# A change to a kernel

A Trainium2 kernel in raw Bass. Each change is traced through the code before it is run; then its result is given, and at the end why.

## The inputs

From the reference program:

~~~python
D_MODEL = 1024
BATCH = 1
SEQ = 512
DEPTH = 1
HEAD_DIM = 64
A_HEADS = 8
A_KV = 2
A_GROUP = A_HEADS // A_KV
A_WINDOW = 128
B_HEADS = 8
B_KV = 2
B_GROUP = B_HEADS // B_KV
CMP_LEN = 32
CMP_STRIDE = 16
CMP_HIDDEN = 256
SLC_LEN = 64
SLC_TOPK = 16
B_WINDOW = 512
Q_BLOCK = 128
REL_BUCKETS = 32
REL_MAX_EXACT = 16
REL_MAX_DIST = 128
PEER_HEADS = 8
PEER_KEYS = 128
PEER_EXPERTS = PEER_KEYS * PEER_KEYS
PEER_QDIM = 256
PEER_HALF = PEER_QDIM // 2
PEER_TOPK = 16
PEER_CHUNK = 128
PLE_DIM = 256
EPS = 1e-6
A_QW = A_HEADS * HEAD_DIM
A_KVW = A_KV * HEAD_DIM
B_QW = B_HEADS * HEAD_DIM
B_KVW = B_KV * HEAD_DIM
IN_SPLIT_SIZES = (A_QW, A_KVW, A_KVW, B_QW, B_KVW, B_KVW, B_KVW, B_KVW, B_KVW, B_KVW, 3 * B_HEADS, 2 * D_MODEL)
IN_COLS = sum(IN_SPLIT_SIZES)
kernel_name = "hybrid_swa_nsa_peer_block"
_drawn_inputs = setup_inputs
def setup_inputs(seed: int = 0) -> dict:
    key = jax.random.key(seed)
    ks = jax.random.split(key, 32)
    f32 = jnp.float32
    def nrm(k, shape, scale):
        return jax.random.normal(k, shape, f32) * scale
    L, D = DEPTH, D_MODEL
    return {
        'x': nrm(ks[0], (BATCH, SEQ, D), 1.0),
        'p': nrm(ks[1], (DEPTH, BATCH, SEQ, PLE_DIM), 1.0),
        'g_mix': 1.0 + nrm(ks[2], (L, D), 0.05),
        'w_in': nrm(ks[3], (L, D, IN_COLS), D ** -0.5),
        'a_sink': nrm(ks[4], (L, A_KV, A_GROUP), 0.5),
        'rel_bias': nrm(ks[5], (REL_BUCKETS, A_HEADS + B_HEADS), 0.5),
        'cmp_pos': nrm(ks[6], (L, CMP_LEN, HEAD_DIM), 0.1),
        'cmp_k_w1': nrm(ks[7], (L, CMP_LEN * HEAD_DIM, CMP_HIDDEN), (CMP_LEN * HEAD_DIM) ** -0.5),
        'cmp_k_w2': nrm(ks[8], (L, CMP_HIDDEN, HEAD_DIM), CMP_HIDDEN ** -0.5),
        'cmp_v_w1': nrm(ks[9], (L, CMP_LEN * HEAD_DIM, CMP_HIDDEN), (CMP_LEN * HEAD_DIM) ** -0.5),
        'cmp_v_w2': nrm(ks[10], (L, CMP_HIDDEN, HEAD_DIM), CMP_HIDDEN ** -0.5),
        'w_up_a': nrm(ks[11], (L, A_QW, D), A_QW ** -0.5),
        'w_up_b': nrm(ks[12], (L, B_QW, D), B_QW ** -0.5),
        'w_o': nrm(ks[13], (L, D, D), D ** -0.5),
        'g_ffn': 1.0 + nrm(ks[14], (L, D), 0.05),
        'peer_wq': nrm(ks[15], (L, D, PEER_HEADS * PEER_QDIM), D ** -0.5),
        'peer_k1': nrm(ks[16], (L, PEER_KEYS, PEER_HALF), PEER_HALF ** -0.5),
        'peer_k2': nrm(ks[17], (L, PEER_KEYS, PEER_HALF), PEER_HALF ** -0.5),
        'peer_u': nrm(ks[18], (L, PEER_EXPERTS, D), D ** -0.5),
        'peer_v': nrm(ks[19], (L, PEER_EXPERTS, D), 0.5),
        'g_ple': 1.0 + nrm(ks[20], (L, D), 0.05),
        'w_ple_gate': nrm(ks[21], (L, D, D), D ** -0.5),
        'w_ple': nrm(ks[22], (L, PLE_DIM, D), PLE_DIM ** -0.5),
        'g_final': 1.0 + nrm(ks[23], (D,), 0.05),
    }
def setup_inputs(seed=0):
    import zlib
    import numpy as np
    out = dict(_drawn_inputs(seed))
    spreads = {}
    factors = {'a_sink': 6.374, 'g_ple': 6.548}
    for name, (base, spread) in spreads.items():
        noise = np.random.default_rng([zlib.crc32(name.encode()), seed]).standard_normal(out[name].shape)
        drawn = base * np.exp(spread * noise) if base else spread * noise
        out[name] = __import__('jax').numpy.asarray(drawn.astype(out[name].dtype))
    for name, factor in factors.items():
        out[name] = (out[name] * factor).astype(out[name].dtype)
    return out
~~~

## The kernel

This version passes the check below. Parts that the changes do not touch are left out, as marked.

~~~python
import math
from contextlib import ExitStack
import numpy as np
import concourse.bass as bass
from concourse import mybir
D = 1024
S = 512
P = 128
TILES = S // P
KC = D // P
HALF = 512
DH = 64
# ... lines 13 to 16 left out
CMP_LEN, CMP_STRIDE, CMP_HID = 32, 16, 256
NCMP = S // CMP_STRIDE - CMP_LEN // CMP_STRIDE + 1
LPAIR = CMP_LEN // 2
PK = 128
PH = 8
TK = 16
COLS = PH * TK
PLE = 256
EPS = 1e-6
NEG = -1e30
# ... lines 27 to 53 left out
SLOTS = 8
NG = 2
DT = (TILES - NG) * P
CHUNKS = PK
SRING = 4
WGRP = 4
# ... lines 60 to 67 stand in the diff
DOT_OF_STEP = [-(-TOP_SPAN * s // TOP_UNITS) + 2 for s in range(TOP_UNITS)]
CHAINS = 6
LATE = 4
HT = 2 * P
# ... lines 72 to 85 left out
def build(nc, a, out):
    f32, i32, u32 = mybir.dt.float32, mybir.dt.int32, mybir.dt.uint32
    ALU, ACT, AX = mybir.AluOpType, mybir.ActivationFunctionType, mybir.AxisListType
    V, T, A, G = nc.vector, nc.tensor, nc.scalar, nc.gpsimd
    ctx = ExitStack()
    with ctx:
        def sb(name, shape, dt=f32):
            return ctx.enter_context(nc.sbuf_tensor(name, shape, dt))
        def sem(name):
            return ctx.enter_context(nc.semaphore(name))
        ident = sb("ident", [P, P])
        iota = sb("iota", [P, P])
        small = sb("small", [P, 8 + 8 + CMP_LEN + 8 + 256 + 256])
        gmix, gple = small[:, 0:8], small[:, 8:16]
        posT = small[:, 16:48]
        sink = small[:, 48:56]
        w2 = small[:, 56:312].rearrange("p (v h d) -> p v h d", v=2, h=2)
        pkeys = small[:, 312:568].rearrange("p (h n) -> p h n", h=2)
        eidx = sb("eidx", [P, NG * COLS], i32)
        gate = sb("gate", [P, NG * COLS])
        stat = sb("stat", [P, 64])
        dots = sb("dots", [P, NG, COLS])
        wts = sb("wts", [P, NG, COLS])
        relb = sb("relb", [BUCKETS + 1, 2 * HEADS])
        epsc = sb("epsc", [P, 1])
        candno = sb("candno", [P, NCAND])
        late_gelu = sb("late_gelu", [P, LATE, DT])
        ARENA = 50176
        ar = sb("arena", [P, ARENA])
        def place(start, shape, dt=None):
            n = int(np.prod(shape))
            assert start + n <= ARENA, (start, shape)
            v = ar[:, start:start + n]
            if dt is not None:
                v = v.bitcast(dt)
            if len(shape) == 2:
                v = v.rearrange("p (a b) -> p a b", a=shape[0])
            if len(shape) == 3:
                v = v.rearrange("p (a b c) -> p a b c", a=shape[0], b=shape[1])
            return v, start + n
# ... lines 126 to 132 left out
        assert end == ARENA
        early, _ = place(SL, [TILES, D])
        slots = [place(SL + i * D, [D])[0] for i in range(SLOTS - 2)] + [xs[:, t, :] for t in range(NG, TILES)]
# ... lines 136 to 143 stand in the diff
        at = 0
        hT, at = place(at, [KC, S])
# ... lines 146 to 167 left out
        mixed, _ = place(0, [CHUNKS, DT])
# ... lines 169 to 195 left out
        h2T1, h2e = place(H2, [KC, HT])
        assert h2e == SL
        tops, ra = place(120 * DT - 1808, [PH, TK])
        posu, ra = place(ra, [PH, TK], u32)
        posf, ra = place(ra, [PH, TK])
        esel, ra = place(ra, [PH, TK])
        gdif, ra = place(ra, [TILES, COLS])
        gsum, ra = place(ra, [PH])
        grec, ra = place(ra, [PH])
        first, ra = place(ra, [2, COLS])
# ... lines 206 to 215 stand in the diff
        gfin, ta = place(ta, [D])
        tT, ta = place(ta, [2, KC, P])
        tsig, ta = place(ta, [2, D])
        tjunk, ta = place(ta, [D])
        assert ta <= 68 * DT
        hot, hot_end = place(cme, [S + P])
        assert hot_end <= SL
        hot = hot[0:BUCKETS + 1, :]
        psum = ctx.enter_context(nc.psum_tensor("psum", [P, 8, HALF], f32))
# ... lines 225 to 237 stand in the diff
        consts_loaded = sem("consts_loaded")
        rel_loaded = sem("rel_loaded")
# ... lines 240 to 265 left out
        dve_step = sem("dve_step")
# ... lines 267 to 288 left out
        matches_found = sem("matches_found")
        matches_numbered = sem("matches_numbered")
# ... lines 291 to 296 stand in the diff
        rows_back = sem("rows_back")
        stream_loaded = [sem(f"stream_loaded{i}") for i in range(SRING)]
        split_ready = sem("split_ready")
        dense_gates_ready = sem("dense_gates_ready")
        picks_turned = sem("picks_turned")
        picks_out = sem("picks_out")
        dense_scores = sem("dense_scores")
        dense_gelu = sem("dense_gelu")
        hot1_ready = sem("hot1_ready")
        hot2_apart = sem("hot2_apart")
        hot2_gated = sem("hot2_gated")
        mix_made = sem("mix_made")
        mix_applied = sem("mix_applied")
        mix_copied = sem("mix_copied")
# ... lines 311 to 330 left out
        SWA, SLC, WIN, CMP = range(4)
# ... lines 332 to 398 left out
        def _(sp):
            for t in range(TILES):
                sp.dma_start(xs[:, t, :], a["x"][t * P:(t + 1) * P, :]).then_inc(x_loaded[t], 16)
            sp.dma_start(small[:, :], a["small"]).then_inc(consts_loaded, 16)
            sp.dma_start(relb[0:BUCKETS, :], a["rel_bias"]).then_inc(rel_loaded, 16)
            sp.dma_start(hot[:, :], a["hot"]).then_inc(rel_loaded, 16)
            for b in range(NBLK):
# ... lines 406 to 420 left out
                if b == B_WQ0 + RING:
                    sp.wait_ge(wo_added, 2 * NG)
                    for t in range(NG):
                        sp.dma_start(xdram[t, :, :], xs[:, t, :]).then_inc(rows_stashed, 16)
                if b == B_WQ1 + RING - 1:
                    sp.wait_ge(wo_added, 2 * TILES)
                    for t in range(NG, TILES):
                        sp.dma_start(xdram[t, :, :], xs[:, t, :]).then_inc(rows_stashed, 16)
            for i in range(2 * CHUNKS):
# ... lines 430 to 435 left out
                if i == CHUNKS + SRING - 1:
                    sp.wait_ge(mix_made, WG)
                    for t in range(NG):
                        sp.dma_start(xs[:, t, :], xdram[t, :, :]).then_inc(rows_back, 16)
                if i == CHUNKS + FIRST_TAIL:
                    sp.wait_ge(row_used, low_slots)
# ... lines 442 to 464 left out
        def _(pool):
            G.memset(epsc[:, :], EPS).then_inc(pool_consts_set, 1)
            G.iota(iota[:, :], pattern=[[1, P]], base=0, channel_multiplier=0,
                   allow_small_or_imprecise_dtypes=True).then_inc(pool_consts_set, 1)
            G.memset(ident[:, :], 0.0).then_inc(pool_consts_set, 1)
            G.memset(cmask, 0.0).then_inc(pool_consts_set, 1)
            pool.wait_ge(pool_consts_set, 4)
            G.affine_select(out=ident[:, :], in_=ident[:, :], compare_op=ALU.not_equal, fill=1.0, base=0,
                            pattern=[[-1, P]], channel_multiplier=1).then_inc(pool_consts_set, 1)
            G.affine_select(out=cmask, in_=cmask, compare_op=ALU.is_ge, fill=NEG, base=-(CMP_LEN - 1),
                            pattern=[[P, TILES], [-CMP_STRIDE, NCMP]], channel_multiplier=1).then_inc(pool_consts_set, 1)
            for i, (n, rh, br) in enumerate(BATCH):
                w = NCMP if br == CMP else P * len(key_tiles(n, br))
                pool.wait_ge(scale_ready, i + 1)
                for r in range(REP):
# ... lines 480 to 487 stand in the diff
                    pool.wait_ge(experts_known, 1)
                if n == 4 * 8:
                    pool.wait_ge(experts_known, 2)
                if n == COLS // 2:
                    pool.wait_ge(experts_known, 3)
                if n == COLS:
                    pool.wait_ge(experts_known, 4)
# ... lines 495 to 507 stand in the diff
                    pool.wait_ge(experts_known, 3)
                if t == 2:
# ... lines 510 to 513 left out
                G.tensor_copy(idxf, idxu[t % 2]).then_inc(numbers_step, 1)
                pool.wait_ge(numbers_step, steps + 1)
                i4 = idxf.rearrange("p (h s) k -> p h s k", s=2)
                G.tensor_scalar(i4[:, :, 0, :], i4[:, :, 0, :], float(PK), None, ALU.mult).then_inc(numbers_step, 1)
                pool.wait_ge(numbers_step, steps + 2)
                off = 0
                for a0, na, b0, b1 in LOW_RUNS + HIGH_RUNS:
                    nb = b1 - b0
                    d = cidx[:, :, off:off + na * nb].rearrange("p h (x y) -> p h x y", x=na)
                    last = G.tensor_tensor(d, i4[:, :, 0, a0:a0 + na].unsqueeze(3).broadcast_to([P, PH, na, nb]),
                                           i4[:, :, 1, b0:b1].unsqueeze(2).broadcast_to([P, PH, na, nb]), ALU.add)
                    off += na * nb
                last.then_inc(numbers_made, 1)
            def number_matches(t, c):
                h0, h1, k0, n = chain(c)
                eq = matches(t, c)
                pool.wait_ge(numbers_made, t)
                pool.wait_ge(matches_found, CHAINS * (t - 1) + c + 1)
# ... lines 532 to 545 stand in the diff
                        apply_late(FIRST_MIX + step - 1)
                        if step == WG:
                            for c in range(FIRST_MIX + WG, CHUNKS):
                                apply_late(c)
                for t in range(1, TILES):
                    step = FIRST_STEP[t]
                    after_low, after_high = [DOT_OF_STEP[step + x] + SLOTS for x in (2, 3)]
                    if n == (SLOTS - 1 if t == 1 else DOT_OF_STEP[step - 1] + SLOTS):
# ... lines 554 to 559 left out
        def _(act):
            nac = [0]
            def after(ins):
                nac[0] += 1
                ins.then_inc(act_step, 1)
                act.wait_ge(act_step, nac[0])
# ... lines 566 to 568 left out
            def first_root(t):
                A.activation(stat[:, 4 + t:5 + t], stat[:, t:t + 1], ACT.Sqrt, scale=1.0 / D,
                             bias=epsc[:, :]).then_inc(rms_ready, 1)
# ... lines 572 to 582 left out
            for k in range(KC):
                act.wait_ge(rows_turned, k + 1)
                A.activation(hT[:, k, :], ps[k][:, :], ACT.Copy, scale=gmix[:, k:k + 1]).then_inc(hT_ready, 1)
            for j in range(11):
                act.wait_ge(proj_ready, j + 1)
                q = j < 4 or 5 <= j < 9
                A.activation(qk[:, j, :], ps[j % 8], ACT.Copy, scale=SCALE if q else 1.0).then_inc(proj_out, 1)
            for t in range(TILES):
                act.wait_ge(proj_ready, ZT + t + 1)
                A.activation(vn[:, t, :], ps[(ZT + t) % 8][:, 0:NAT_COLS], ACT.Copy).then_inc(proj_out, 1)
# ... lines 593 to 601 left out
            def pt_evac(i):
                n, rh, br = BATCH[i]
                rowsn = NCMP if br == CMP else P
                for q in range(PAIRS[i], PAIRS[i + 1]):
                    if q % 2 == 0:
# ... lines 607 to 609 left out
                        A.activation(pts[0:rowsn, q % 4, :], ps[5 + q % 2][0:rowsn, :], ACT.Copy).then_inc(turned_out_act, 1)
            for i in range(len(BATCH) + 2):
                if i >= 2:
                    pt_evac(i - 2)
                if i < len(BATCH):
# ... lines 615 to 619 left out
                    for r in range(REP):
                        last = A.activation(sw[:, i % 3, r, 0:w], sw[:, i % 3, r, 0:w], ACT.Exp,
                                            bias=nm[:, i, r:r + 1], accum_out=den[:, i, r:r + 1])
# ... lines 623 to 632 left out
            def peer_norm(t0, t1):
                for t in range(t0, t1):
                    act.wait_ge(wo_added, 2 * t + 2)
                    norm_rows(t, 8, hn)
                    A.activation(stat[:, 12 + t:13 + t], stat[:, 8 + t:9 + t], ACT.Sqrt, scale=1.0 / D,
                                 bias=epsc[:, :]).then_inc(rms_ready, 1)
            def turned_evac(h2T, h):
                for b in range(4):
                    act.wait_ge(rows_turned, KC + 4 * h + b + 1)
                    A.activation(h2T[:, 2 * b:2 * b + 2, :], ps[4 * h + b].rearrange("p (a b) -> p a b", a=2),
                                 ACT.Copy).then_inc(hT_ready, 1)
            def query_evac(h, p):
                act.wait_ge(query_ready, PH * h + p + 1)
                A.activation(qT[:, 2 * p:2 * p + 2, :], ps[4 + p % 2].rearrange("p (a b) -> p a b", a=2),
                             ACT.Copy).then_inc(query_out, 1)
            def score_evac(h, p):
                act.wait_ge(keyscores_ready, PH * h + p + 1)
                for t in range(2):
                    A.activation(s12[2 * h + t][:, 2 * p:2 * p + 2, :],
                                 ps[6 + p % 2][:, t * 2 * PK:(t + 1) * 2 * PK].rearrange("p (a b) -> p a b", a=2),
                                 ACT.Copy).then_inc(keyscores_out, 1)
# ... lines 654 to 659 left out
            def gate_exp(t):
                act.wait_ge(gate_args_ready, t + 1)
                A.activation(gdif[:, t, :], gdif[:, t, :], ACT.Exp).then_inc(gate_exps_ready, 1)
            def tail_norm(o):
                t = ORDER[o]
                act.wait_ge(sum_out, o + 1)
                A.activation(tjunk, xs[:, t, :], ACT.Square, accum_out=stat[:, 16 + t:17 + t]).then_inc(tail_rms, 1)
                act.wait_ge(tail_rms, 2 * o + 1)
                A.activation(stat[:, 32 + t:33 + t], stat[:, 16 + t:17 + t], ACT.Sqrt, scale=1.0 / D, bias=epsc[:, :]).then_inc(tail_rms, 1)
            def tail_gate(o):
                t = ORDER[o]
                act.wait_ge(tail_rrms, o + 1)
                for c in range(2):
                    act.wait_ge(tail_gate_made, 2 * o + c + 1)
                    A.activation(tsig[:, o % 2, c * HALF:(c + 1) * HALF], ps[TURN_BANK[o] + c], ACT.Sigmoid,
                                 scale=stat[:, 36 + t:37 + t]).then_inc(tail_gate_ready, 1)
            def tail_last_norm(o):
                t = ORDER[o]
                act.wait_ge(tail_added, o + 1)
                A.activation(tjunk, xs[:, t, :], ACT.Square, accum_out=stat[:, 20 + t:21 + t]).then_inc(final_rms, 1)
                act.wait_ge(final_rms, 2 * o + 1)
                A.activation(stat[:, 40 + t:41 + t], stat[:, 20 + t:21 + t], ACT.Sqrt, scale=1.0 / D, bias=epsc[:, :]).then_inc(final_rms, 1)
            def tail_last_in_halves():
# ... lines 683 to 685 left out
                for c in range(2):
                    half = slice(c * HALF, (c + 1) * HALF)
                    act.wait_ge(tail_gate_made, 2 * o + c + 1)
                    A.activation(tsig[:, o % 2, half], ps[TURN_BANK[o] + c], ACT.Sigmoid,
                                 scale=stat[:, 36 + t:37 + t]).then_inc(tail_gate_ready, 1)
# ... lines 691 to 693 left out
                    A.activation(tjunk[:, half], xs[:, t, half], ACT.Square,
                                 accum_out=stat[:, 48 + c:49 + c]).then_inc(final_rms, 1)
                    act.wait_ge(final_rms, 2 * o + 2 * c + 1)
                    if c == 0:
                        A.activation(stat[:, 50:51], stat[:, 48:49], ACT.Identity, scale=1.0 / D,
                                     bias=epsc[:, :]).then_inc(final_rms, 1)
                    else:
                        A.activation(stat[:, 40 + t:41 + t], stat[:, 49:50], ACT.Sqrt, scale=1.0 / D,
                                     bias=stat[:, 50:51]).then_inc(final_rms, 1)
# ... lines 703 to 706 left out
            for t in range(NG):
                act.wait_ge(rows_normed, TILES + NG)
                A.activation(dot_rows[t], hn[t], ACT.Copy).then_inc(dot_rows_ready, 1)
            turned_evac(h2T1, 1)
            heads_evac(1)
# ... lines 712 to 729 stand in the diff
                act.wait_ge(mix_made, g + 1)
                A.activation(mixed[:, c0:CHUNKS, WGRP * g:WGRP * (g + 1)],
                             mix_bank(g).rearrange("p (j c) -> p c j", j=WGRP)[:, c0:CHUNKS, :],
                             ACT.Copy).then_inc(mix_copied, 1)
            def part_hots(g):
                if g >= 2:
                    act.wait_ge(mix_made, g - 1)
                for j in range(WGRP):
                    tok = WGRP * g + j
                    last = A.activation(hot2[:, g % 2, j, :], iota[:, :], ACT.Abs, scale=-1.0,
                                        bias=pickT[:, 1, tok:tok + 1])
                last.then_inc(hot2_apart, 1)
            def gate_hots(g):
# ... lines 743 to 756 stand in the diff
                    act.wait_ge(picks_out, 3)
                g = c - FIRST_MIX
                if 1 <= g <= WG:
                    copy_mix(g - 1)
                if 0 <= g + 1 < WG:
                    if g == -1:
# ... lines 763 to 770 stand in the diff
                    gate_exp(3)
                if c == FIRST_MIX + 8:
# ... lines 773 to 787 left out
        def _(dve):
            ndv = [0]
            def after(ins):
                ndv[0] += 1
                ins.then_inc(dve_step, 1)
                dve.wait_ge(dve_step, ndv[0])
            V.memset(relb[BUCKETS:BUCKETS + 1, :], NEG).then_inc(mask_row_set, 1)
            def first_square(t):
                dve.wait_ge(x_loaded[t], 16)
                V.tensor_tensor_reduce(out=early[:, t, :], in0=xs[:, t, :], in1=xs[:, t, :], scale=1.0, scalar=0.0,
                                       op0=ALU.mult, op1=ALU.add, accum_out=stat[:, t:t + 1]).then_inc(squares_ready, 1)
            def first_norm(t):
                dve.wait_ge(rms_ready, t + 1)
                after(V.reciprocal(stat[:, 24 + t:25 + t], stat[:, 4 + t:5 + t]))
                V.tensor_scalar(early[:, t, :], xs[:, t, :], stat[:, 24 + t:25 + t], None, ALU.mult).then_inc(rows_normed, 1)
# ... lines 803 to 819 left out
            for kv in range(2):
                j = 11 + kv
                dve.wait_ge(proj_ready, j + 1)
                for g in range(GROUPS):
                    src = ps[j % 8][g * DH:(g + 1) * DH, :]
                    for par in range(2):
# ... lines 826 to 828 left out
                        V.tensor_tensor(cm[par * DH:(par + 1) * DH, kv, :, g * NCMP:(g + 1) * NCMP], v, pos,
                                        ALU.add).then_inc(windows_ready, 1)
# ... lines 831 to 840 left out
            def scores(i):
# ... lines 842 to 855 left out
                for j in range(4):
# ... lines 857 to 859 left out
                    bias = (biasA if br == SWA else biasB)[:, h, w - 1::-1]
                    dve.wait_ge(scores_ready, 4 * i + j + 1)
                    V.tensor_tensor_reduce(out=sw[:, i % 3, u, 0:w], in0=ps[j][:, 0:w], in1=bias,
                                           scale=1.0, scalar=sink[:, h:h + 1] if br == SWA else NEG,
# ... lines 864 to 866 left out
                if br == SWA:
                    after(ins)
                    ins = V.tensor_tensor(by_group(esk[:, i, :]), heads_of(sink, rh), by_group(nm[:, i, :]), ALU.add)
# ... lines 870 to 999 left out
            def number_experts(t, h0, h1, k0, n):
                nh = h1 - h0
                eq = scratch(t)[:, 0:nh * 8 * n].rearrange("p (h k c) -> p h k c", h=nh, k=8)
                shape = [P, nh, 8, n]
# ... lines 1004 to 1007 left out
            def find_matches(t, c):
                h0, h1, k0, n = chain(c)
                shape = [P, h1 - h0, 8, n]
# ... lines 1011 to 1047 left out
            def tail_turned(o):
                for c in range(2):
                    dve.wait_ge(tail_turned_pe, 2 * o + c + 1)
                    V.tensor_tensor(tT[:, o % 2, 4 * c:4 * c + 4, :], ps[TURN_BANK[o] + c].rearrange("p (a b) -> p a b", a=4),
                                    gple[:, 4 * c:4 * c + 4].unsqueeze(2).broadcast_to([P, 4, P]), ALU.mult).then_inc(tail_lhs_ready, 1)
            def tail_add(o):
# ... lines 1054 to 1060 left out
                V.tensor_tensor(xs[:, t, :], xs[:, t, :], tsig[:, o % 2, :], ALU.add).then_inc(tail_added, 1)
            def tail_out(o):
# ... lines 1063 to 1065 left out
                V.scalar_tensor_tensor(xs[:, t, :], xs[:, t, :], stat[:, 44 + t:45 + t], gfin,
                                       ALU.mult, ALU.mult).then_inc(tile_done, 1)
            def add_in_halves():
# ... lines 1069 to 1071 left out
                for c in range(2):
# ... lines 1073 to 1075 left out
                    V.tensor_tensor(xs[:, t, half], xs[:, t, half], tsig[:, o % 2, half], ALU.add).then_inc(tail_added, 1)
            def out_in_halves():
# ... lines 1078 to 1081 left out
                for c in range(2):
                    half = slice(c * HALF, (c + 1) * HALF)
                    V.scalar_tensor_tensor(xs[:, t, half], xs[:, t, half], stat[:, 44 + t:45 + t], gfin[:, half],
                                           ALU.mult, ALU.mult).then_inc(tile_done, 1)
            def add_dense(t):
# ... lines 1087 to 1089 left out
                else:
                    dve.wait_ge(values_made, CHUNKS)
# ... lines 1092 to 1110 left out
            add_mixer(2)
            add_mixer(3)
            peer_norm(2, 4)
# ... lines 1114 to 1120 stand in the diff
                                       scale=1.0, scalar=0.0, op0=ALU.mult, op1=ALU.add,
                                       accum_out=dots[:, t, col:col + 1]).then_inc(row_used, 1)
            def weigh(t):
                dve.wait_ge(gelu_ready, t + 1)
                V.tensor_tensor(wts[:, t, :], dots[:, t, :], gate[:, t * COLS:(t + 1) * COLS],
                                ALU.mult).then_inc(weights_ready, 1)
# ... lines 1127 to 1133 stand in the diff
                if k == 0:
                    V.tensor_scalar(early_sum, row_slot(n), w, None, ALU.mult).then_inc(row_used, 1)
# ... lines 1136 to 1142 stand in the diff
                dve.wait_ge(row_gathered[n % SLOTS], 16 * (n // SLOTS + 1))
                if k == k0 + 1:
                    V.tensor_scalar(odd, row, w, None, ALU.mult).then_inc(row_used, 1)
                    return
                to = odd if (k - k0) % 2 else xs[:, t, :] if t else early_sum
# ... lines 1148 to 1154 stand in the diff
                V.tensor_tensor(xs[:, t, :], xs[:, t, :], odd, ALU.add).then_inc(sum_out, 1)
            def apply_mix(g):
                c0 = first_copied(g)
                dve.wait_ge(mix_copied, g + 1)
                dve.wait_ge(dense_gelu, c0)
                at = mixed[:, 0:c0, WGRP * g:WGRP * (g + 1)]
                V.tensor_tensor(at, at, mix_bank(g).rearrange("p (j c) -> p c j", j=WGRP)[:, 0:c0, :],
                                ALU.mult).then_inc(mix_applied, 1)
            def later_top(t, step):
# ... lines 1164 to 1174 left out
                if step == 4:
                    for c in range(3, CHAINS):
                        sum_matches(t, c)
                    if t < NG:
                        publish(t, 0, PH, 0, TK)
                    else:
                        split(t)
# ... lines 1182 to 1187 stand in the diff
            dve.wait_ge(dot_rows_ready, NG)
            dve.wait_ge(rows_turned, KC + 8)
            for k in range(EARLY_DOTS):
                dot(*divmod(k, COLS))
                step, off = divmod((k - 2) * TOP_UNITS, TOP_SPAN)
# ... lines 1193 to 1203 left out
                    gates(0)
                    gates(1)
# ... lines 1206 to 1231 stand in the diff
            weigh(1)
            dve.wait_ge(sum_out, 1)
            for k in range(COLS):
# ... lines 1235 to 1238 left out
                    tail_turned(0)
                if k == 84:
# ... lines 1241 to 1255 stand in the diff
                if k == 122:
                    tail_out(1)
# ... lines 1258 to 1265 left out
        def _(pe):
# ... lines 1267 to 1530 left out
            def turn_picks():
                pe.wait_ge(split_ready, 2)
                pe.wait_ge(dense_gates_ready, 2)
                for t in range(2):
                    T.transpose(ps[4][:, t * P:(t + 1) * P], first[:, t, :], ident[:, :])
                for t in range(2):
                    last = T.transpose(ps[4][:, DT + t * P:DT + (t + 1) * P], second[:, t, :], ident[:, :])
                last.then_inc(picks_turned, 1)
# ... lines 1539 to 1551 stand in the diff
                last.then_inc(mix_made, 1)
            for c in range(CHUNKS):
                if c == TURN_AT:
                    turn_picks()
                u = next_block(c)
                if c < 2:
                    pe.wait_ge(keyscores_out, 4 * PH - 2 + 2 * c)
# ... lines 1559 to 1572 stand in the diff
                    last = T.matmul(ps[VALUE_BANK[t] + h], mixed[:, c, t * P:(t + 1) * P],
                                    stream[:, c % SRING, h * HALF:(h + 1) * HALF],
                                    start=(c == 0), stop=(c == CHUNKS - 1))
                return last
            for c in range(CHUNKS - SRING):
# ... lines 1578 to 1584 left out
                values(c, 1).then_inc(values_made, 1)
# ... lines 1586 to 1589 left out
            for c in range(CHUNKS - SRING, CHUNKS):
                values(c, 1).then_inc(values_made, 1)
# ... lines 1592 to 1601 left out
def lay_out(i):
# ... lines 1603 to 1631 left out
    small = np.concatenate([
# ... lines 1633 to 1666 left out
~~~

## The check

Each version is built for the chip and then run in the instruction-level simulator with its race detector on. The run must end, and the outputs must be finite and agree with the reference within bounds. A version can fail by a data race, a semaphore race, a deadlock, NaN or inf, wrong values, a read of memory that it has not written, or a refusal by the build. The simulator fills memory that was never written with NaN and refuses most reads of bytes that still belong to an earlier tile. The race detector takes semaphore waits and drains, with what follows from them, as order. Queue order serves between TensorE's matmuls and transposes, except in the row-tile case below; on another engine it does not order a compute instruction's write after an earlier compute instruction's read, whatever the distance. It also counts as data races, when nothing orders them, two engines on one PSUM bank and 32-partition quadrant, reads included; two matmuls from different row tiles of one tiling mode into one bank and quadrant; and two Pool instructions in which different Q7 cores both read or both write the same 16 partitions, the cores being counted from each operand's start partition. A wait on an engine's compute instruction covers its earlier compute instructions. Most reads of SBUF or PSUM bytes last written under another tensor's name are refused, padding included.

## Change 1, to the kernel above

~~~diff
--- before.py
+++ after.py
@@ -60,8 +60,15 @@
 WG = DT // WGRP
 FIRST_MIX = 62
 TURN_AT = 60
-EARLY_DOTS = 134
-STEP_ROWS = (2, 2, 3)
+EARLY_DOTS = 136
+STEP_ROWS = (2, 2, 2, 2, 3)
+MID = 16
+MID_PARTS = P // MID
+MID_AT = 176
+MID_GELU = FIRST_MIX + 30
+MID_BACK = FIRST_MIX + 36
+DN = DT - MID
+MID_FIRST = DN // WGRP
 TOP_UNITS = 23
 TOP_SPAN = 119
 FIRST_STEP = {1: 0, 2: 13, 3: 18}
@@ -136,8 +143,11 @@
         assert SL + (SLOTS - 2) * D <= XS
         def rows_taken(step):
             return EARLY_DOTS + sum(STEP_ROWS[s % len(STEP_ROWS)] for s in range(step))
-        early_sums = rows_taken(WG + 1) - NG * COLS
-        low_slots = NG * COLS + -(-early_sums // SLOTS) * SLOTS
+        u_rows = NG * COLS + MID
+        early_sums = rows_taken(WG + 1) - u_rows
+        low_slots = u_rows + -(-early_sums // SLOTS) * SLOTS
+        def u_row(i):
+            return i if i < MID_AT else i + MID
         vslots = slots[:SLOTS - 2] + [place(H2 + i * D, [D])[0] for i in range(2)]
         def row_slot(n):
             return (slots if n < low_slots else vslots)[n % SLOTS]
@@ -206,10 +216,21 @@
         second, ra = place(ra, [2, COLS])
         gateD, ra = place(ra, [2, COLS])
         assert ra == 120 * DT
+        mid_h, rm = place(120 * DT - 1808, [D])
+        mid_pick, rm = place(rm, [2, P])
+        mid_sel, rm = place(rm, [2, MID])
+        mid_idx, rm = place(rm, [MID], i32)
+        mid_dots, rm = place(rm, [MID])
+        mid_same_part, rm = place(rm, [MID_PARTS])
+        mid_same_token, rm = place(rm, [MID])
+        mid_wide, rm = place(rm, [P])
+        assert rm <= 120 * DT
         pickT, _ = place(ODD, [4, DT])
         hot1, ha = place(XS, [2, WGRP, P])
         hot2, ha = place(ha, [2, WGRP, P])
         assert ha == XS + NG * D
+        h_wide = (hot1[:, 1, :, :], hot2[:, 1, :, :])
+        token_wide = hot2[:, 0, 0, :]
         wpg, ta = place(0, [KC, D])
         wple, ta = place(ta, [2, D])
         pT, ta = place(ta, [2, S])
@@ -225,13 +246,15 @@
         ps = [psum[:, i, :] for i in range(8)]
         dot_rows = [psum[:, 2 * t:2 * t + 2, :].rearrange("p a b -> p (a b)") for t in range(NG)]
         def chunk_scores(c):
-            return ps[6 + c % 2][:, 0:DT]
+            return ps[6 + c % 2][:, 0:DN]
         def mix_bank(g):
             return ps[4 + g % 2]
         def groups_before(c):
             return min(max(c - FIRST_MIX, 0), WG)
         def first_copied(g):
-            return FIRST_MIX + g + 1
+            return FIRST_MIX + g + 1 if g < MID_FIRST else 0
+        def late_groups(c):
+            return min(groups_before(c), MID_FIRST)
         rdram = nc.dram_tensor("bias_rows", (2 * HEADS, S + P), f32, kind="Internal").ap()
         xdram = nc.dram_tensor("late_rows", (TILES, P, D), f32, kind="Internal").ap()
         x_loaded = [sem(f"x_loaded{t}") for t in range(TILES)]
@@ -291,6 +314,14 @@
         gate_args_ready = sem("gate_args_ready")
         gate_exps_ready = sem("gate_exps_ready")
         experts_known = sem("experts_known")
+        mid_wide_ready = sem("mid_wide_ready")
+        mid_spread = sem("mid_spread")
+        mid_known = sem("mid_known")
+        mid_rows_made = sem("mid_rows_made")
+        mid_rows_out = sem("mid_rows_out")
+        mid_gelu = sem("mid_gelu")
+        mid_weighed = sem("mid_weighed")
+        mid_weights_out = sem("mid_weights_out")
         row_gathered = [sem(f"row_gathered{b}") for b in range(SLOTS)]
         row_used = sem("row_used")
         rows_stashed = sem("rows_stashed")
@@ -480,8 +511,22 @@
                     last = G.tensor_scalar(sw[:, i % 3, r, 0:w], sw[:, i % 3, r, 0:w],
                                            scl[:, i, r:r + 1], None, ALU.mult)
                 last.then_inc(probs_ready, 1)
+            def fetch(n, table, picks):
+                if n >= SLOTS:
+                    pool.wait_ge(row_used, n - SLOTS + 1)
+                if low_slots <= n < low_slots + SLOTS and n % SLOTS >= SLOTS - 2:
+                    pool.wait_ge(dense_scores, CHUNKS)
+                G.indirect_dma_start(out=row_slot(n), out_offset=None, in_=table,
+                                     in_offset=bass.IndirectOffsetOnAxis(ap=picks, axis=0)
+                                     ).then_inc(row_gathered[n % SLOTS], 16)
             def gather(n):
-                values, k = divmod(n, NG * COLS)
+                if MID_AT <= n < MID_AT + MID:
+                    c = n - MID_AT
+                    if c == 0:
+                        pool.wait_ge(mid_known, 1)
+                    fetch(n, a["u"], mid_idx[:, c:c + 1])
+                    return
+                values, k = divmod(n - MID if n >= MID_AT else n, NG * COLS)
                 col = k // COLS * COLS + PICK_ORDER[k % COLS]
                 if n == 0:
                     pool.wait_ge(merged, 2 * KC)
@@ -495,13 +540,7 @@
                 if n == SLOTS - 2:
                     pool.wait_ge(rows_stashed, 16 * TILES)
                     pool.wait_ge(rows_normed, 2 * TILES)
-                if n >= SLOTS:
-                    pool.wait_ge(row_used, n - SLOTS + 1)
-                if low_slots <= n < low_slots + SLOTS and n % SLOTS >= SLOTS - 2:
-                    pool.wait_ge(dense_scores, CHUNKS)
-                G.indirect_dma_start(out=row_slot(n), out_offset=None, in_=a["v"] if values else a["u"],
-                                     in_offset=bass.IndirectOffsetOnAxis(ap=eidx[:, col:col + 1], axis=0)
-                                     ).then_inc(row_gathered[n % SLOTS], 16)
+                fetch(n, a["v"] if values else a["u"], eidx[:, col:col + 1])
             def number_pairs(t):
                 steps = 2 * (t - 1)
                 if t == 1:
@@ -532,14 +571,14 @@
                 G.tensor_tensor(eq, eq, cidx[:, h0:h1, 0:n].unsqueeze(2).broadcast_to([P, h1 - h0, 8, n]),
                                 ALU.mult).then_inc(matches_numbered, 1)
             def apply_late(c):
-                late = WGRP * groups_before(c)
+                late = WGRP * late_groups(c)
                 if late == 0:
                     return
                 pool.wait_ge(dense_gelu, c + 1)
-                pool.wait_ge(mix_copied, groups_before(c))
+                pool.wait_ge(mix_copied, late_groups(c))
                 G.tensor_tensor(mixed[:, c, 0:late], mixed[:, c, 0:late], late_gelu[:, c % LATE, 0:late],
                                 ALU.mult).then_inc(late_applied, 1)
-            for n in range(2 * NG * COLS):
+            for n in range(2 * NG * COLS + MID):
                 gather(n)
                 for step in range(1, WG + 1):
                     if n == rows_taken(step) + SLOTS - 1:
@@ -712,18 +751,18 @@
             gate_exp(0)
             gate_exp(1)
             def gelu_dots(t):
-                act.wait_ge(row_used, COLS * (t + 1))
+                act.wait_ge(row_used, u_row(COLS * (t + 1) - 1) + 1)
                 A.activation(dots[:, t, :], dots[:, t, :], ACT.Gelu_apprx_tanh).then_inc(gelu_ready, 1)
             def dense_activate(c):
-                late = WGRP * groups_before(c)
+                late = WGRP * late_groups(c)
                 sc = chunk_scores(c)
                 act.wait_ge(dense_scores, c + 1)
                 if late:
                     if c - LATE > FIRST_MIX:
                         act.wait_ge(late_applied, c - LATE - FIRST_MIX)
                     last = A.activation(late_gelu[:, c % LATE, 0:late], sc[:, 0:late], ACT.Gelu_apprx_tanh)
-                if late < DT:
-                    last = A.activation(mixed[:, c, late:DT], sc[:, late:DT], ACT.Gelu_apprx_tanh)
+                if late < DN:
+                    last = A.activation(mixed[:, c, late:DN], sc[:, late:DN], ACT.Gelu_apprx_tanh)
                 last.then_inc(dense_gelu, 1)
             def copy_mix(g):
                 c0 = first_copied(g)
@@ -743,14 +782,28 @@
                 act.wait_ge(hot2_apart, g + 1)
                 for j in range(WGRP):
                     tok = WGRP * g + j
-                    last = A.activation(hot2[:, g % 2, j, :], hot2[:, g % 2, j, :], ACT.Relu,
-                                        scale=pickT[:, 3, tok:tok + 1], bias=pickT[:, 2, tok:tok + 1])
+                    if g < MID_FIRST:
+                        last = A.activation(hot2[:, g % 2, j, :], hot2[:, g % 2, j, :], ACT.Relu,
+                                            scale=pickT[:, 3, tok:tok + 1], bias=pickT[:, 2, tok:tok + 1])
+                    else:
+                        last = A.activation(hot2[:, g % 2, j, :], hot2[:, g % 2, j, :], ACT.Relu, scale=-1.0, bias=1.0)
                 last.then_inc(hot2_gated, 1)
+            def widen():
+                act.wait_ge(rows_stashed, 16 * TILES)
+                A.activation(token_wide.rearrange("p (q c) -> p q c", c=MID),
+                             ident[:, P - MID:P].unsqueeze(1).broadcast_to([P, MID_PARTS, MID]), ACT.Copy).then_inc(mid_wide_ready, 1)
+                for k in range(KC):
+                    last = A.activation(h_wide[k // 4][:, k % 4, :].rearrange("p (q c) -> p q c", c=MID),
+                                        h2T1[:, k, DN:DT].unsqueeze(1).broadcast_to([P, MID_PARTS, MID]), ACT.Copy)
+                    if k % 4 == 3:
+                        last.then_inc(mid_wide_ready, 1)
             for c in range(CHUNKS):
+                if c == 48:
+                    widen()
                 if c == 8:
                     act.wait_ge(experts_known, 3)
                 if c == TURN_AT:
-                    act.wait_ge(picks_turned, 2)
+                    act.wait_ge(picks_turned, 3)
                     A.activation(pickT[:, 0:2, :], ps[4].rearrange("p (a b) -> p a b", a=2), ACT.Copy).then_inc(picks_out, 1)
                     A.activation(pickT[:, 2, :], ps[5][:, 0:DT], ACT.Copy).then_inc(picks_out, 1)
                     A.activation(pickT[:, 3, :], ps[5][:, 0:DT], ACT.Copy, scale=-1.0).then_inc(picks_out, 1)
@@ -763,8 +816,17 @@
                         act.wait_ge(rows_stashed, 16 * TILES)
                     part_hots(g + 1)
                 dense_activate(c)
+                if c == TURN_AT + 1:
+                    act.wait_ge(mid_rows_made, 1)
+                    for b in range(2):
+                        A.activation(mid_h[:, b * HALF:(b + 1) * HALF], ps[4 + b], ACT.Copy).then_inc(mid_rows_out, 1)
+                if c == MID_BACK:
+                    A.activation(pickT[:, 2, DN:DT], ps[6 + c % 2][:, DT:DT + MID], ACT.Copy).then_inc(mid_weights_out, 1)
                 if 0 <= g + 1 < WG:
                     gate_hots(g + 1)
+                if c == MID_GELU:
+                    act.wait_ge(row_used, MID_AT + MID)
+                    A.activation(mid_dots, mid_dots, ACT.Gelu_apprx_tanh).then_inc(mid_gelu, 1)
                 if c == 40:
                     gate_exp(2)
                 if c == 54:
@@ -1114,7 +1176,7 @@
             number_high(0, 3)
             publish(0, 0, 8, 8, 16)
             def dot(t, k):
-                n = t * COLS + k
+                n = u_row(t * COLS + k)
                 col = PICK_ORDER[k]
                 dve.wait_ge(row_gathered[n % SLOTS], 16 * (n // SLOTS + 1))
                 V.tensor_tensor_reduce(out=row_slot(n), in0=dot_rows[t], in1=row_slot(n),
@@ -1127,7 +1189,7 @@
                 dve.wait_ge(weights_ready, t + 1)
             early_sum = psum[:, 0:2, :].rearrange("p a b -> p (a b)")
             def sum_early(k):
-                n = NG * COLS + k
+                n = u_rows + k
                 w = wts[:, 0, PICK_ORDER[k]:PICK_ORDER[k] + 1]
                 dve.wait_ge(row_gathered[n % SLOTS], 16 * (n // SLOTS + 1))
                 dve.wait_ge(row_used, n)
@@ -1136,7 +1198,7 @@
                     return
                 V.scalar_tensor_tensor(early_sum, row_slot(n), w, early_sum, ALU.mult, ALU.add).then_inc(row_used, 1)
             def accumulate(t, k):
-                n = (NG + t) * COLS + k
+                n = u_rows + t * COLS + k
                 w = wts[:, t, PICK_ORDER[k]:PICK_ORDER[k] + 1]
                 k0 = 0 if t else early_sums
                 row = row_slot(n)
@@ -1148,7 +1210,7 @@
                 dve.wait_ge(row_used, n if k == k0 else n - 1)
                 V.scalar_tensor_tensor(to, row, w, to, ALU.mult, ALU.add).then_inc(row_used, 1)
             def close(t):
-                dve.wait_ge(row_used, (NG + t + 1) * COLS)
+                dve.wait_ge(row_used, u_rows + (t + 1) * COLS)
                 if t == 0:
                     dve.wait_ge(rows_back, 16 * NG)
                     after(V.tensor_tensor(xs[:, t, :], xs[:, t, :], early_sum, ALU.add))
@@ -1182,6 +1244,14 @@
             def make_hots(g):
                 if g >= 2:
                     dve.wait_ge(mix_made, g - 1)
+                if g >= MID_FIRST:
+                    dve.wait_ge(mid_weights_out, 1)
+                    for j in range(WGRP):
+                        tok = WGRP * g + j
+                        last = V.tensor_scalar(hot1[:, g % 2, j, :], iota[:, :], pickT[:, 0, tok:tok + 1],
+                                               pickT[:, 2, tok:tok + 1], ALU.is_equal, ALU.mult)
+                    last.then_inc(hot1_ready, 1)
+                    return
                 V.tensor_tensor(hot1[:, g % 2, :, :], iota[:, :].unsqueeze(1).broadcast_to([P, WGRP, P]),
                                 pickT[:, 0, WGRP * g:WGRP * (g + 1)].unsqueeze(2).broadcast_to([P, WGRP, P]),
                                 ALU.is_equal).then_inc(hot1_ready, 1)
@@ -1206,26 +1276,58 @@
                 if k == EARLY_DOTS - 13:
                     gates(2)
                     gates(3)
+            def spread_picks():
+                apart = [P, 2, MID_PARTS, MID]
+                V.tensor_reduce(mid_same_part, ident[:, :].rearrange("p (q c) -> p q c", c=MID), AX.X, ALU.add)
+                after(V.tensor_reduce(mid_same_token, ident[:, :].rearrange("p (q c) -> p c q", c=MID), AX.X, ALU.add))
+                V.tensor_tensor(mid_pick.rearrange("p a (q c) -> p a q c", c=MID),
+                                ps[5][:, DT:2 * DT].rearrange("p (a q c) -> p a q c", a=2, c=MID),
+                                mid_same_part.unsqueeze(1).unsqueeze(3).broadcast_to(apart), ALU.mult).then_inc(mid_spread, 1)
+                dve.wait_ge(mid_spread, 1)
+                after(V.tensor_reduce(mid_sel, mid_pick.rearrange("p a (q c) -> p a c q", c=MID), AX.X, ALU.add))
+                V.tensor_copy(mid_idx, mid_sel[:, 0, :]).then_inc(mid_known, 1)
+            def mid_dot(c):
+                n = MID_AT + c
+                if c == 0:
+                    dve.wait_ge(mid_rows_out, 2)
+                dve.wait_ge(row_gathered[n % SLOTS], 16 * (n // SLOTS + 1))
+                V.tensor_tensor_reduce(out=row_slot(n), in0=mid_h, in1=row_slot(n), scale=1.0, scalar=0.0,
+                                       op0=ALU.mult, op1=ALU.add, accum_out=mid_dots[:, c:c + 1]).then_inc(row_used, 1)
+            def weigh_mid():
+                dve.wait_ge(mid_gelu, 1)
+                after(V.tensor_tensor(mid_dots, mid_dots, mid_sel[:, 1, :], ALU.mult))
+                shape = [P, MID_PARTS, MID]
+                V.tensor_tensor(mid_wide.rearrange("p (q c) -> p q c", c=MID), mid_dots.unsqueeze(1).broadcast_to(shape),
+                                mid_same_part.unsqueeze(2).broadcast_to(shape), ALU.mult).then_inc(mid_weighed, 1)
             def take_row(n):
-                if n < NG * COLS:
-                    dot(*divmod(n, COLS))
+                if MID_AT <= n < MID_AT + MID:
+                    mid_dot(n - MID_AT)
                     return
-                if n == NG * COLS:
+                if n < u_rows:
+                    dot(*divmod(n - MID if n >= MID_AT else n, COLS))
+                    return
+                if n == u_rows:
                     weigh(0)
-                sum_early(n - NG * COLS)
+                sum_early(n - u_rows)
             dve.wait_ge(picks_out, 3)
             dve.wait_ge(rows_stashed, 16 * TILES)
             make_hots(0)
+            spread_picks()
             taken = EARLY_DOTS
             for s in range(WG + 1):
-                if s + 1 < WG:
+                if 1 <= s < WG - 1:
                     make_hots(s + 1)
-                if s >= 1:
+                if 1 <= s <= MID_FIRST:
                     apply_mix(s - 1)
+                if s == MID_GELU - FIRST_MIX + 3:
+                    weigh_mid()
                 more = STEP_ROWS[s % len(STEP_ROWS)]
                 for n in range(taken, taken + more):
                     take_row(n)
                 taken += more
+                if s == 0:
+                    dve.wait_ge(mid_rows_made, 1)
+                    make_hots(1)
             for k in range(early_sums, COLS):
                 accumulate(0, k)
             close(0)
@@ -1241,15 +1343,15 @@
                     tail_add(0)
                 if k == 90:
                     tail_out(0)
-                if k == 102:
+                if k == 92:
                     add_dense(2)
-                if k == 103:
+                if k == 93:
                     add_dense(3)
                     tail_scale(1)
-                if k == 105:
+                if k == 95:
                     tail_turned(1)
                     tail_scale(2)
-                if k == 106:
+                if k == 96:
                     tail_turned(2)
                 if k == 119:
                     tail_add(1)
@@ -1539,13 +1641,26 @@
                 for t in range(2):
                     last = T.transpose(ps[5][:, t * P:(t + 1) * P], gateD[:, t, :], ident[:, :])
                 last.then_inc(picks_turned, 1)
+                pe.wait_ge(mid_wide_ready, 3)
+                T.matmul(ps[5][:, DT:DT + P], token_wide, esel.rearrange("p h k -> p (h k)"), start=True, stop=True)
+                T.matmul(ps[5][:, DT + P:DT + 2 * P], token_wide, gateD[:, 1, :], start=True,
+                         stop=True).then_inc(picks_turned, 1)
+            def mid_rows():
+                pe.wait_ge(picks_out, 3)
+                pe.wait_ge(mid_spread, 1)
+                for k in range(KC):
+                    last = T.matmul(ps[4 + k // 4][:, (k % 4) * P:(k % 4 + 1) * P],
+                                    h_wide[k // 4][:, k % 4, :], ident[:, :], start=True, stop=True)
+                last.then_inc(mid_rows_made, 1)
             def mix(g):
                 pe.wait_ge(hot1_ready, g + 1)
                 pe.wait_ge(hot2_gated, g + 1)
                 if g < 2:
-                    pe.wait_ge(picks_out, 3)
+                    pe.wait_ge(mid_rows_out, 2)
+                elif g - 2 < MID_FIRST:
+                    pe.wait_ge(mix_applied, g - 1)
                 else:
-                    pe.wait_ge(mix_applied, g - 1)
+                    pe.wait_ge(mix_copied, g - 1)
                 for j in range(WGRP):
                     last = T.matmul(mix_bank(g)[:, j * P:(j + 1) * P], hot1[:, g % 2, j, :], hot2[:, g % 2, j, :],
                                     start=True, stop=True)
@@ -1559,14 +1674,20 @@
                 else:
                     pe.wait_ge(dense_gelu, c - 1)
                 for k in range(KC):
-                    last = T.matmul(chunk_scores(c), u[:, k * P:(k + 1) * P], h2T1[:, k, :], start=(k == 0), stop=(k == KC - 1))
+                    last = T.matmul(chunk_scores(c), u[:, k * P:(k + 1) * P], h2T1[:, k, 0:DN], start=(k == 0), stop=(k == KC - 1))
+                if c == MID_BACK:
+                    pe.wait_ge(mid_weighed, 1)
+                    last = T.matmul(ps[6 + c % 2][:, DT:DT + MID], mid_wide, mid_same_token, start=True, stop=True)
                 last.then_inc(dense_scores, 1)
+                if c == TURN_AT + 1:
+                    mid_rows()
                 if c == 0:
                     scores(1, PH - 1)
                 if 0 <= c - FIRST_MIX < WG:
                     mix(c - FIRST_MIX)
             pe.wait_ge(dense_gelu, CHUNKS)
-            pe.wait_ge(mix_applied, WG)
+            pe.wait_ge(mix_applied, MID_FIRST)
+            pe.wait_ge(mix_copied, WG)
             pe.wait_ge(late_applied, CHUNKS - 1 - FIRST_MIX)
             def values(c, t):
                 for h in range(2):
~~~

### Trace

1. Inventory, in diff order.
 - Constants: EARLY_DOTS 136, STEP_ROWS (2,2,2,2,3), MID 16, MID_PARTS 8, MID_AT 176, MID_GELU 92, MID_BACK 98. With DT = 256: DN 240, WG 64, MID_FIRST 60.
 - Row numbering: u_rows 272, u_row(), low_slots.
 - New views mid_h, mid_pick, mid_sel, mid_idx, mid_dots, mid_same_part, mid_same_token and mid_wide, from arena word 120*DT-1808. h_wide and token_wide lie over hot1/hot2.
 - chunk_scores is narrowed to 240 columns; first_copied gives 0 for g >= 60; late_groups is added.
 - Eight new semaphores.
 - Pool: fetch, gather through mid_idx, 528 rows in all, apply_late by late_groups.
 - ScalarE: gelu_dots threshold, 240-column activate, gate_hots for g >= 60, widen at c = 48, picks_turned 3, mid_h evacuation at c = 61, pickT weights at c = 98, GELU at c = 92.
 - VectorE: row renumbering, make_hots for late groups, spread_picks, mid_dot, weigh_mid, apply_mix only for 1 <= s <= MID_FIRST, a moved make_hots(1), and tail steps moved from k = 102..106 to 92..96.
 - TensorE: two matmuls into ps[5], mid_rows into ps[4] and ps[5], new mix waits, the 240-wide scores and the matmul at c = 98.

2. Row counts. Rows taken start at 136, with 11 per five steps. Fifteen steps reach 169; s = 15, 16 and 17 reach 175; s = 18 takes 175 and 176. Thus mid_dot(0) is at s = 18, and row 191 is taken at s = 25. The GELU at c = 92 waits for row_used 192, which is consistent. u_row(255) + 1 = 272 for gelu_dots(1), also consistent.

3. Widened operands. Do widen's writes collide with later hot writes? `token_wide` is hot2[0][0]; TensorE reads it before the third picks_turned, and ScalarE waits for 3 at c = 60, ahead of part_hots(0) at c = 61. h_wide occupies group slot 1; part_hots(1) runs at c = 62, after `act.wait_ge(mid_rows_made, 1)`. VectorE's make_hots(1) also follows `dve.wait_ge(mid_rows_made, 1)`. These lines close it.

4. Banks 4 and 5. spread_picks reads ps[5] after `dve.wait_ge(picks_out, 3)`, so ScalarE's reads are finished. mid_rows overwrites ps[4]/ps[5] after picks_out 3 and mid_spread 1, and that increment sits on the multiply that reads ps[5]. mix(0) and mix(1) wait for mid_rows_out 2. No two engines meet on these banks here.

5. Progress around c = 60 to 62. VectorE makes hots 0, runs spread_picks, takes rows 136 and 137, then waits for mid_rows_made. TensorE needs mid_spread and picks_out only, neither of which lies behind that VectorE wait. No cycle appears at this point.

6. Layout of the mid views. `mixed` begins at word 0 with 256 words a chunk. 120*256-1808 = 28912 = chunk 112, column 240.
 - mid_h: 28912..29935, chunk 112 column 240 through chunk 116 column 239.
 - mid_pick: 29936..30191, chunk 116 column 240 through chunk 117 column 239.
 - mid_sel: 30192..30223, chunk 117 columns 240..255 and chunk 118 columns 0..15; the second half, mid_sel[:, 1, :], is chunk 118 columns 0..15.
 - mid_idx: chunk 118 columns 16..31.
 - mid_dots: chunk 118 columns 32..47.
 - mid_wide: chunk 118 columns 72..199.
 The sum is 1496 <= 1808, so the assert holds. All of it lies inside `mixed`.

7. Who else writes those words while they are live? dense_activate touches chunk c only, and reaches 113 long after c = 98. copy_mix differs: `A.activation(mixed[:, c0:CHUNKS, WGRP * g:WGRP * (g + 1)], ...)`. For g = 0, c0 = 63, so it writes columns 0..3 of chunks 63..127. That includes chunk 113 (mid_h[16..19]), chunk 117 (mid_pick) and chunk 118 columns 0..3 (mid_sel[:, 1, 0:4]). Before the change, first, second and gateD had been read by turn_picks at c = 60, ahead of mixing; the new views outlive that moment.

8. Is copy_mix(0) at least ordered against spread_picks? VectorE order: make_hots(0) increments hot1_ready to 1; the multiply increments mid_spread; then the reduce reads mid_pick and writes mid_sel; then tensor_copy reads mid_sel, writes mid_idx and increments mid_known.
 copy_mix(0) waits for mix_made 1. mix(0) waits for hot1_ready 1, hot2_gated 1 and mid_rows_out 2. mid_rows_out follows mid_rows_made, which needs picks_out 3 and mid_spread 1. hot2_gated comes from ScalarE itself.
 Everything in that chain from VectorE is at or before the mid_spread multiply. mid_known is awaited only by Pool, at row 176. The next VectorE increment on this path, hot1_ready 2, gates mix(1), not mix(0).
 So ScalarE's write to chunk 117 columns 0..3 and chunk 118 columns 0..3 is unordered with VectorE's reduce, which reads the former and writes the latter. In the opposite direction, apply_mix(0) waits for mix_copied 1 only at s = 1, after the reduce. Nothing orders the pair: a data race.

9. The same fault later. At s = 18, mid_dot(0) reads all of mid_h. copy_mix(18) writes chunk 113 columns 72..75, that is mid_h[88..91]. Its mix(18) needs hot1_ready 19, made at s = 17, and mix_applied 17, from apply_mix(16) at s = 17. mid_dot(0) follows apply_mix(17), which waits for mix_copied 18 only. So copy_mix(18) and mid_dot(0) are unordered too.

10. Value consequences. Pool's row 176 needs row_used 169. Row 168 is taken at s = 14, after apply_mix(13), so copies 4..7 have already replaced mid_idx with floating-point mix weights. A nonzero weight read as int32 is a huge index, so an out-of-bounds gather could follow. mid_h is also partly overwritten by then, and mid_dots and mid_wide would in turn overwrite mix weights. These lie behind step 8 in the program.

11. Operand legality, briefly. spread_picks' multiply has one PSUM input and one SBUF input, within the Trainium skill's limit of one PSUM tensor input on VectorE. Every new matmul writes PSUM from SBUF operands, and the indices are read from SBUF. No build refusal shows in the printed lines.

12. Weighing. The earliest fault is the unordered pair copy_mix(0) on ScalarE against the mid_sel reduce on VectorE, found from waits alone and so independent of timing. The mid_h race comes next in kind. The clobbered indices and wrong sums would surface later than the first race. The forecast is a data race, with an out-of-bounds gather as the runner-up.

Verdict before the run: it fails with a data race (chance of passing: 4 in 100).

### Result

The version failed with a data race.

~~~text
RaceCondition: Single-core race (core 0)
WRITE(arena) without proper synchronization with prior op READ(arena) which is DVE instruction #1365, but this WRITE is only synchronized with DVE instructions through #1364.
Prior Instruction I-7037 : DVE TensorReduce wait:S[mid_spread]>=1 out=[dt.float32@arena_set+30192:[[50176, 128], [1, 32]]] in=[dt.float32@arena_set+29936:[[50176, 128], [128, 2], [1, 16], [16, 8]]] op=AluOpType.add axis=AxisListType.X  update:S[dve_step]++1
Current Instruction I-4092 : ACT Activation wait:S[mix_made]>=1 out=[dt.float32@arena_set+16128:[[50176, 128], [256, 65], [1, 4]]] in=[dt.float32@psum_set+2111:[[4096, 128], [1, 65], [128, 4]], 0, 1, 0] func=ActivationFunctionType.Copy  update:S[mix_copied]++1
~~~

## Trying a fix

Step 8 found this. DVE #1365 is the `mid_sel` reduce, reading `mid_pick` at arena 29936; I-4092 is `copy_mix(0)`, whose `mixed` write from 16128 crosses both views. The repair must keep every live mid view off columns being copied, including `mid_h` from step 9.

~~~diff
--- before.py
+++ after.py
@@ -217,13 +217,12 @@
         gateD, ra = place(ra, [2, COLS])
         assert ra == 120 * DT
-        mid_h, rm = place(120 * DT - 1808, [D])
-        mid_pick, rm = place(rm, [2, P])
-        mid_sel, rm = place(rm, [2, MID])
-        mid_idx, rm = place(rm, [MID], i32)
-        mid_dots, rm = place(rm, [MID])
-        mid_same_part, rm = place(rm, [MID_PARTS])
-        mid_same_token, rm = place(rm, [MID])
-        mid_wide, rm = place(rm, [P])
-        assert rm <= 120 * DT
+        mid_h = mixed[:, 112:120, P:DT]
+        mid_pick = mixed[:, 120:122, P:DT]
+        mid_sel = wts[:, 1, 0:32].rearrange("p (a b) -> p a b", a=2)
+        mid_idx = wts[:, 1, 32:48].bitcast(i32)
+        mid_dots = wts[:, 1, 48:64]
+        mid_same_part = wts[:, 1, 64:72]
+        mid_same_token = wts[:, 1, 72:88]
+        mid_wide = wts[:, 0, :]
         pickT, _ = place(ODD, [4, DT])
         hot1, ha = place(XS, [2, WGRP, P])
@@ -820,5 +819,6 @@
                     act.wait_ge(mid_rows_made, 1)
                     for b in range(2):
-                        A.activation(mid_h[:, b * HALF:(b + 1) * HALF], ps[4 + b], ACT.Copy).then_inc(mid_rows_out, 1)
+                        A.activation(mid_h[:, 4 * b:4 * b + 4, :], ps[4 + b].rearrange("p (a b) -> p a b", a=4),
+                                     ACT.Copy).then_inc(mid_rows_out, 1)
                 if c == MID_BACK:
                     A.activation(pickT[:, 2, DN:DT], ps[6 + c % 2][:, DT:DT + MID], ACT.Copy).then_inc(mid_weights_out, 1)
@@ -1292,6 +1292,7 @@
                     dve.wait_ge(mid_rows_out, 2)
                 dve.wait_ge(row_gathered[n % SLOTS], 16 * (n // SLOTS + 1))
-                V.tensor_tensor_reduce(out=row_slot(n), in0=mid_h, in1=row_slot(n), scale=1.0, scalar=0.0,
-                                       op0=ALU.mult, op1=ALU.add, accum_out=mid_dots[:, c:c + 1]).then_inc(row_used, 1)
+                wide_row = row_slot(n).rearrange("p (a b) -> p a b", a=8)
+                after(V.tensor_tensor(wide_row, mid_h, wide_row, ALU.mult))
+                V.tensor_reduce(mid_dots[:, c:c + 1], row_slot(n), AX.X, ALU.add).then_inc(row_used, 1)
             def weigh_mid():
                 dve.wait_ge(mid_gelu, 1)
~~~

Columns 128 to 255 of chunks 112 to 121 stay untouched until `copy_mix(32)`, which `hot1_ready` 33 orders after `mid_dot(15)`. The small views and `mid_wide` use `wts`, likely idle until `weigh(0)` at row 272. SBUF space is unchanged. The split dot adds a waited reduction. The main risks are an earlier owner of chunks 120 and 121 in left-out lines, and a further fault that the first race hid. Chance of passing: 72 in 100.

The patched version failed with a data race.

~~~text
RaceCondition: Single-core race (core 0)
WRITE(arena) without proper synchronization with prior op READ(arena) which is Activation instruction #1066, but this WRITE is only synchronized with Activation instructions through #1060.
Prior Instruction I-5069 : ACT Activation wait:S[mix_made]>=62 out=[dt.float32@arena_set+42496:[[50176, 128], [1, 128]]] in=[dt.float32@iota_set:[[128, 128], [1, 128]], dt.float32@arena_set+45564:[[50176, 128], [1, 1]], -1, 0] func=ActivationFunctionType.Abs 
[cut]
~~~

### A second try, on top of the first

The first race is gone; another that it hid now shows. I-5069 reads arena 45564: with `pickT` at 45056 that is `pickT[:, 1, 252]`, so it is `part_hots(63)`. The message is cut before the writer. It is likely VectorE's `odd` write in `accumulate(0, early_sums + 1)`, since `pickT` and likely `odd` share `ODD`. Before the change, `apply_mix(63)` made VectorE wait for `mix_copied` 64. Now `if 1 <= s <= MID_FIRST:` stops at `mix_copied` 60, and the wait for `mix_made` 62 in `make_hots(63)` covers ScalarE only through `gate_hots(61)`. VectorE must wait for `mix_copied` `WG` before `accumulate`; ScalarE issues that copy after `part_hots(63)`, and it follows `mix(63)`, so `make_hots(63)`'s reads are covered too.

~~~diff
--- before.py
+++ after.py
@@ -1330,4 +1330,5 @@
                     dve.wait_ge(mid_rows_made, 1)
                     make_hots(1)
+            dve.wait_ge(mix_copied, WG)
             for k in range(early_sums, COLS):
                 accumulate(0, k)
~~~

The wait orders every `pickT` read by ScalarE and VectorE before `odd` is written. It closes no cycle: `mix(63)` needs `hot1_ready` 64, made at s = 62, and Pool's step 64 needs row 275 used, taken before s = 64. ScalarE's copy 63 needs nothing later from VectorE. The remaining risk is a further race or wrong values behind this one, in the value rows or the left-out tail. Chance of passing: 77 in 100.

The patched version passed the check.

The passing run bears out the wait on `mix_copied` `WG`. The first try's hunks were run without that wait and stopped at the second race, and the patched version was not run on a chip. The count in the second message fits the guessed writer: `gate_hots(62)` and `copy_mix(61)` are #1061 to #1065, so #1060 is `dense_activate(123)`. `accumulate(0, early_sums + 1)` waits for row 280, which Pool fetches after `apply_late(123)` has waited for that instruction, so this path reaches further than the wait for `mix_made` 62 and still stops short of `part_hots(63)`. That `odd` shares `ODD`, and that `wts` and chunks 120 and 121 were free, were guesses at left-out lines. The patch cures both faults. It gives up the fused `tensor_tensor_reduce` in `mid_dot` for two instructions with a wait between them, and holds `accumulate(0, ...)` behind the last copy.

## Why change 1 failed

The check's rule decides both races: only waits and drains, with what follows from them, order two engines.

In the earlier kernel chunks 117 to 119 held `first`, `second` and `gateD`. `turn_picks` read them before `picks_out` 3, which `mix(0)` awaited, so `copy_mix` found them finished with.

The second fault falls under the same rule. Taking the last four groups out of `apply_mix` also took away the waits that ordered ScalarE's last `pickT` reads before VectorE went on to `accumulate`: `apply_mix(63)` had waited for `mix_copied` 64 and for `dense_gelu` 126, and ScalarE signals both after `gate_hots(63)`.

A chip would be harmed by the first fault. The Trainium skill's architecture page says that engines run in parallel unless a semaphore orders them. Beyond timing, copies 4..7 always overwrite `mid_idx` before row 176 is fetched.

The trace in hindsight. The forecast was right, and step 8 decided it: it followed `mix_made` back to the `mid_spread` multiply and saw that the reduce lies after it. The message names the pair from that step in which the reduce reads chunk 117.

The second race in step 9 (`copy_mix(18)` against `mid_dot(0)`) and the clobbered `mid_idx` in step 10 follow from the code, but the first run stopped before them. The patched version has neither: `mid_idx` lies in `wts`, and `mid_h` in columns that no copy reaches before its last read.

The trace did not follow what `if 1 <= s <= MID_FIRST:` removed. VectorE's waits for the last four copies and for the later `dense_gelu` counts went with the calls, and the run after the first try showed the race that this left.

To carry over. When new scratch is laid over a buffer that another engine fills by columns, compute which of its words each strided write hits, and trace that write's wait back to the last use of the scratch, not to the instruction before it. When a change drops a call, list the waits inside it and find what else they ordered.
